# A change to a kernel

A Trainium2 kernel in Tile for eight cores. Each change is traced through the code before it is run; then its result is given, and at the end why.

## The inputs

From the reference program:

~~~python
D_MODEL = 1024
BATCH = 1
SEQ = 256
DEPTH = 2
GRID_W = 64
CTX_LEN = 256
N_MIXERS = 2
RET_HEADS = 4
RET_QK_DIM = D_MODEL // RET_HEADS
RET_V_DIM = 2 * D_MODEL // RET_HEADS
RET_CHUNK = 128
NAT_HEAD_DIM = 32
NAT_HEADS = D_MODEL // NAT_HEAD_DIM
NAT_WIN_ROWS = 8
NAT_WIN_COLS = 16
MLP_HIDDEN = 4 * D_MODEL
ROPE_BASE = 10000.0
LN_EPS = 1e-5
DN_ALPHA = (2.0 * DEPTH) ** 0.25
DN_BETA = (8.0 * DEPTH) ** -0.25
N_RET_LAYERS = (DEPTH + 1) // 2
N_NAT_LAYERS = DEPTH // 2
kernel_name = 'hybrid_retention_natten_dit'
_drawn_inputs = setup_float32
def setup_float32(seed: int = 0) -> dict:
    key = jax.random.key(0)
    ks = jax.random.split(key, 17)
    f32 = jnp.float32
    def nrm(k, shape, scale):
        return jax.random.normal(k, shape, f32) * scale
    qk_w = RET_HEADS * RET_QK_DIM
    v_w = RET_HEADS * RET_V_DIM
    base_decay = jnp.log(-jnp.log(1.0 - 2.0 ** (-5.0 - jnp.arange(RET_HEADS, dtype=f32))))
    return {
        'x': nrm(ks[0], (BATCH, SEQ, D_MODEL), 1.0),
        'c': nrm(ks[1], (BATCH, D_MODEL), 1.0),
        'ctx': nrm(ks[2], (BATCH, CTX_LEN, D_MODEL), 1.0),
        'c_ctx': nrm(ks[3], (D_MODEL,), 1.0),
        'ada_w': nrm(ks[4], (DEPTH, D_MODEL, 6 * D_MODEL), 0.5 * D_MODEL ** -0.5),
        'ada_b': nrm(ks[5], (DEPTH, 6 * D_MODEL), 0.02),
        'ret_w_in': nrm(ks[6], (N_RET_LAYERS, D_MODEL, 2 * qk_w + 2 * v_w), D_MODEL ** -0.5),
        'ret_w_o': nrm(ks[7], (N_RET_LAYERS, v_w, D_MODEL), DN_BETA * v_w ** -0.5),
        'ret_decay': base_decay + nrm(ks[8], (N_RET_LAYERS, 2, RET_HEADS), 0.1),
        'nat_w_in': nrm(ks[9], (N_NAT_LAYERS, D_MODEL, 3 * D_MODEL), D_MODEL ** -0.5),
        'nat_w_o': nrm(ks[10], (N_NAT_LAYERS, D_MODEL, D_MODEL), DN_BETA * D_MODEL ** -0.5),
        'nat_rpb': nrm(ks[11], (N_NAT_LAYERS, NAT_HEADS, 2 * NAT_WIN_ROWS - 1, 2 * NAT_WIN_COLS - 1), 0.1),
        'mlp_w1': nrm(ks[12], (DEPTH, D_MODEL, MLP_HIDDEN), D_MODEL ** -0.5),
        'mlp_w2': nrm(ks[13], (DEPTH, MLP_HIDDEN, D_MODEL), DN_BETA * MLP_HIDDEN ** -0.5),
        'ln_g': 1.0 + nrm(ks[14], (DEPTH, 2, D_MODEL), 0.02),
        'ln_b': nrm(ks[15], (DEPTH, 2, D_MODEL), 0.02),
    }
def setup_float32(seed=0):
    import zlib
    import numpy as np
    out = dict(_drawn_inputs(seed))
    spreads = {}
    factors = {'ada_b': 3.274, 'nat_rpb': 64.0}
    for name, (base, spread) in spreads.items():
        noise = np.random.default_rng([zlib.crc32(name.encode()), seed]).standard_normal(out[name].shape)
        drawn = base * np.exp(spread * noise) if base else spread * noise
        out[name] = jnp.asarray(drawn.astype(out[name].dtype))
    for name, factor in factors.items():
        out[name] = (out[name] * factor).astype(out[name].dtype)
    return out
def setup_inputs():
    return {k: jnp.asarray(v).astype(jnp.bfloat16) for k, v in setup_float32(0).items()}
~~~

## The kernel

This version passes the check below. Parts that the changes do not touch are left out, as marked.

~~~python
import numpy as np
import ml_dtypes
from concourse import mybir, bass
from concourse.libnrt import PhysicalAddress
BF = mybir.dt.bfloat16
F32 = mybir.dt.float32
ALU = mybir.AluOpType
ACT = mybir.ActivationFunctionType
AX = mybir.AxisListType
GROUPS = [list(range(8))]
ALPHA = (2.0 * 2) ** 0.25
EPS = 1e-5
def input_shard_spec():
    c8 = ("core_a", "core_b", "hbm")
    c4 = ("core_a", "core_b")
    return {
# ... lines 17 to 20 left out
        "mlp_w1": (None, None, c8),
# ... lines 22 to 45 left out
def _f32_consts():
# ... lines 47 to 50 left out
    src = (p[:, None] // 16 % 2 == p[None, :] // 64) & (p[:, None] % 16 == p[None, :] % 16)
    q = np.arange(192)
    sre = (q[None, :] // 64 == 1) & (p[:, None] % 16 == q[None, :] % 16)
    return np.concatenate([diff, hm, same / 1024.0, ALPHA * np.eye(128), src / 1024.0, sre / 1024.0], 1).astype(np.float32)
# ... lines 55 to 71 left out
def kernel(tc, ins, outs):
    import contextlib
    nc = tc.nc
    pid = nc.sync.partition_id()
    pid_a = nc.scalar.partition_id()
    jj = pid % 2
    hh = pid // 2
# ... lines 79 to 83 left out
    pad_dram = nc.dram_tensor("rpb_pad", (64, 128), BF)
    with contextlib.ExitStack() as es:
# ... lines 86 to 92 left out
        def bank(shape, dt=F32, nm="bank"):
            return psp.tile(shape, dt, name=nm, tag="bank")
        def after(dma, dep):
            tc.add_manual_dep(dma.ins, dep.ins.name, mybir.DependencyInfo(mybir.DependencyClass.Sync, mybir.DependencyReason.DATA), reason="pace")
            return dma
        V, S_, P_, T_ = nc.vector, nc.scalar, nc.gpsimd, nc.tensor
# ... lines 99 to 105 left out
        V.memset(epsc[:], EPS)
        pad = cst.tile([64, 128], BF, name="pad")
        V.memset(pad[:], 0.0)
        class Block:
            def __init__(self, st, *dsts):
                self.ctx = tc.collective(replica_groups=GROUPS, shared_outs=[d[:] for d in dsts], sems=len(dsts) + 1, stream=st)
                self.cc = self.ctx.__enter__()
                self.dsts, self.n = dsts, 0
            def p2p(self):
                self.passed = self.cc.sems[-1]
                self.told = self.cc.remote_sem_update_broadcast(self.passed).ins
            def swap(self, dst, src):
                arrived = self.cc.sems[self.n]
                self.n += 1
                for arm in tc.SwitchCoreId([mybir.EngineType.Pool], n=128):
# ... lines 121 to 127 stand in the diff
                i = self.cc.remote_dma_broadcast_einops(dst[:] if out is None else out(dst), src, remote_sem=sem, **kw)
                self.cc.wait_inc(sem, i, acquire=[dst[:]])
                if self.n == len(self.dsts):
                    self.ctx.__exit__(None, None, None)
                return dst
            def a2a(self, src, sums=True):
                w = 1028 if sums else 1024
                return self.send(src[:, 0:w].bitcast(F32), out=lambda d: d[:, 0:w].bitcast(F32), rearrange="R (S t) f -> S (R t) f", sizes={"S": 8, "t": 16})
            def half(self, src, n):
                a, b = ((0, 512), (512, 1028))[n]
                return self.send(src[:, a:b].bitcast(F32), out=lambda d: d.bitcast(F32), rearrange="R (S t) f -> S (R t) f", sizes={"S": 8, "t": 16})
            def gather(self, src):
                return self.send(src, out=lambda d: d[:].rearrange("p r j c t -> p r (j c t)"), repeat="R p f -> S p R f")
        def rc_tile(nm, tag):
            return act.tile([128, 1028], BF, name=f"rc{nm}", tag=tag)
        def hT_tile(nm, tag):
# ... lines 144 to 152 stand in the diff
                dsts.append(mf1)
            elif nm[0] == "h":
                dsts += hT_tile(nm[1:], "hT" + nm[1:])
            else:
                rct[nm] = rc_tile(nm, "rc" + nm)
                dsts += [rct[nm][:, 0:512], rct[nm][:, 512:1028]] if nm in ("c0", "m11", "n0", "n1", "f0", "f1") else [rct[nm]]
        xb = Block(0, *dsts, og[0:64], og[64:128])
        xb.p2p()
        cvec = cst.tile([128, 2, 8], BF, name="cvec")
        S_.dma_start(out=cvec[:, 0], in_=ins["c"][0].rearrange("(p k) -> p k", p=128))
        S_.dma_start(out=cvec[:, 1], in_=ins["c_ctx"][:].rearrange("(p k) -> p k", p=128))
        S_.preload_act_table_set("natural_log_exp_and_others")
        adw = [ins["ada_w"][l].rearrange("(p k) n -> p k n", p=128) for l in range(2)]
        aw0a = wts.tile([128, 8, 256], BF, name="aw0a", tag="aw1")
        nc.sync.dma_start(out=aw0a[:], in_=adw[0][:, :, bass.ds(pid * 256, 256)])
        ab0a = cst.tile([128, 2], BF, name="ab0a")
        S_.dma_start(out=ab0a[:], in_=ins["ada_b"][0][bass.ds(pid_a * 256, 256)].rearrange("(b p) -> p b", p=128))
        cid = cst.tile([128, 128], BF, name="cid")
        S_.dma_start(out=cid[:], in_=bfc[:, 0:128])
# ... lines 172 to 177 left out
        nc.sync.dma_start(out=xown[:, 0], in_=ins["x"][0][bass.ds(jj * 128, 128), :])
        nc.sync.dma_start(out=xown[:, 1], in_=ins["ctx"][0][bass.ds(jj * 128, 128), :])
        win = ins["ret_w_in"][0].rearrange("(k p) n -> p k n", p=128)
# ... lines 181 to 186 left out
        V.tensor_scalar(out=th[:], in0=th[:], scalar1=1.0, scalar2=None, op0=ALU.add)
        V.reciprocal(th[:], th[:])
        scv = cst.tile([128, 8, 2], BF, name="scv")
        V.tensor_tensor(out=scv[:].rearrange("p k v -> p v k"), in0=th[:], in1=cvec[:], op=ALU.mult)
        fc = cst.tile([128, 708], F32, name="fc")
        diff, hm, blk, aid = fc[:, 0:128], fc[:, 128:132], fc[:, 132:260], fc[:, 260:388]
        dec = cst.tile([128, 2], BF, name="dec")
        S_.dma_start(out=dec[:], in_=ins["ret_decay"][0].rearrange("a b -> b a").broadcast_to([128, 2]))
        def ada_mm(w, nb):
            ps = bank([128, nb, 2], nm="ps_ada")
            for b in range(nb):
                for k in range(8):
                    T_.matmul(ps[:, b], lhsT=w[:, k, 128 * b:128 * b + 128], rhs=scv[:, k], start=(k == 0), stop=(k == 7))
            return ps
        def ada_send(ps, ab, nb, nm):
            mine = cst.tile([128, 2, nb], F32, name=f"mm{nm}")
            ev = V.tensor_tensor(out=mine[:], in0=ps[:].rearrange("p b v -> p v b"), in1=ab.unsqueeze(1).broadcast_to([128, 2, nb]), op=ALU.add)
            full = xb.send(mine[:], repeat="R p v b -> S p v R b")
            return full[:].rearrange("p v r b -> p v (r b)"), ev
# ... lines 206 to 212 stand in the diff
        after(load_wk(1), ev0)
        nc.sync.dma_start(out=wqk[:, :, 0], in_=win[:, :, bass.ds(hh * 256, 256)])
        wv = wts.tile([128, 8, 512], BF, name="wv", tag="wv")
        nc.sync.dma_start(out=wv[:], in_=win[:, :, bass.ds(hh * 512 + 2048, 512)])
        rope = cst.tile([128, 257], F32, name="rope")
        nc.sync.dma_start(out=rope[:], in_=ropec[bass.ds(jj * 128, 128), :])
        nc.sync.dma_start(out=fc[:, 0:132], in_=f32c[:, 0:132])
        wg = wts.tile([128, 8, 512], BF, name="wg", tag="wg")
        nc.sync.dma_start(out=wg[:], in_=win[:, :, bass.ds(hh * 512 + 4096, 512)])
        cosT = rope[:, 0:128].rearrange("p (r f) -> p r f", r=2).unsqueeze(2).broadcast_to([128, 2, 2, 64])
        sinT = rope[:, 128:256].rearrange("p (r f) -> p r f", r=2).unsqueeze(2).broadcast_to([128, 2, 2, 64])
        J = rope[:, 256:257]
        aw0b = wts.tile([128, 8, 512], BF, name="aw0b", tag="aw1")
# ... lines 226 to 228 left out
        for s in range(2):
            pt = bank([128, 8, 128], BF, nm="ps_xT")
# ... lines 231 to 234 left out
            else:
                S_.copy(xT[:, s], pt[:])
            warm(2)
        nc.sync.dma_start(out=aw0b[:], in_=adw[0][:, :, bass.ds(pid * 512 + 2048, 512)])
        S_.dma_start(out=ab0b[:], in_=ins["ada_b"][0][bass.ds(pid_a * 512 + 2048, 512)].rearrange("(b p) -> p b", p=128))
        warm(4)
        op1 = cst.tile([128, 2, 8], F32, name="op1")
        V.tensor_scalar(out=op1[:], in0=mod0[:, :, 8:16], scalar1=1.0, scalar2=None, op0=ALU.add)
        for s in range(2):
            for k in range(8):
                if k not in (1, 4, 7):
                    V.tensor_scalar(out=hT0[:, s, k], in0=xT[:, s, k], scalar1=op1[:, s, k:k + 1], scalar2=mod0[:, s, k:k + 1], op0=ALU.mult, op1=ALU.add)
# ... lines 247 to 250 left out
        P_.tensor_scalar(out=lam[:], in0=lam[:], scalar1=-1.0, scalar2=None, op0=ALU.mult)
        lf, lb = lam[:, 0:1], lam[:, 1:2]
        sm = cst.tile([128, 12], F32, name="sm")
        P_.tensor_tensor(out=sm[:, 0:1], in0=lf, in1=J, op=ALU.mult)
        P_.tensor_scalar(out=sm[:, 1:2], in0=J, scalar1=-1.0, scalar2=1.0, op0=ALU.mult, op1=ALU.add)
        P_.tensor_tensor(out=sm[:, 1:2], in0=sm[:, 1:2], in1=lb, op=ALU.mult)
        P_.tensor_tensor(out=sm[:, 2:3], in0=sm[:, 0:1], in1=sm[:, 1:2], op=ALU.subtract)
        P_.tensor_tensor(out=sm[:, 3:4], in0=sm[:, 0:1], in1=sm[:, 1:2], op=ALU.add)
        P_.tensor_scalar(out=sm[:, 3:4], in0=sm[:, 3:4], scalar1=128.0, scalar2=None, op0=ALU.mult)
        P_.tensor_scalar(out=sm[:, 4:6], in0=lam[:], scalar1=256.0, scalar2=None, op0=ALU.mult)
        P_.tensor_scalar(out=sm[:, 6:7], in0=J, scalar1=256.0, scalar2=128.0, op0=ALU.mult, op1=ALU.add)
        P_.tensor_scalar(out=sm[:, 7:8], in0=J, scalar1=-256.0, scalar2=384.0, op0=ALU.mult, op1=ALU.add)
        P_.tensor_tensor(out=sm[:, 6:8], in0=sm[:, 6:8], in1=lam[:], op=ALU.mult)
        P_.tensor_scalar(out=sm[:, 8:9], in0=lb, scalar1=-1.0, scalar2=None, op0=ALU.mult)
        nlb = sm[:, 8:9]
        msk = act.tile([128, 2, 2, 128], F32, name="msk", tag="msk")
# ... lines 267 to 269 left out
        P_.tensor_scalar(out=dpos, in0=diff, scalar1=0.0, scalar2=None, op0=ALU.max)
        P_.tensor_scalar(out=dneg, in0=diff, scalar1=0.0, scalar2=None, op0=ALU.min)
        def masks_act():
# ... lines 273 to 278 left out
            S_.activation(msk[:, 1, 0], diff, ACT.Exp, scale=sm[:, 2:3], bias=sm[:, 3:4])
        def masks_pool():
            P_.affine_select(out=e[0], in_=e[0], pattern=[[1, 128]], compare_op=ALU.is_ge, fill=0.0, base=0, channel_multiplier=-1)
            P_.affine_select(out=e[1], in_=e[1], pattern=[[-1, 128]], compare_op=ALU.is_ge, fill=0.0, base=0, channel_multiplier=1)
            P_.tensor_tensor(out=msk[:, 0, 0], in0=e[0], in1=e[1], op=ALU.add)
            P_.tensor_tensor(out=msk[:, 0, 1], in0=e[2], in1=e[3], op=ALU.add)
            P_.tensor_tensor(out=msk[:, 1, 1], in0=e[4], in1=e[5], op=ALU.add)
        qT = act.tile([128, 2, 2, 128], BF, name="qT", tag="qT")
        kT = kv[:, 0:512].rearrange("p (d s t) -> p d s t", d=2, s=2)
        vv = kv[:, 512:1536].rearrange("p (s e) -> p s e", s=2)
        kTp = kvp[:, 0:512].rearrange("p (d s t) -> p d s t", d=2, s=2)
        vvp = kvp[:, 512:1536].rearrange("p (s e) -> p s e", s=2)
        def proj(s, w, n=512, mid=None):
            ps = bank([128, n], nm="ps_proj")
            for k in range(8):
                if mid is not None and k in mid:
                    mid[k]()
                T_.matmul(ps[:], lhsT=hT0[:, s, k], rhs=w[:, k], start=(k == 0), stop=(k == 7))
            return ps
        qkb = act.tile([128, 2, 2, 256], BF, name="qkb", tag="qkb")
        rab = act.tile([128, 2, 256], F32, name="rab", tag="t4d")
        def rope_lat(ps, i):
# ... lines 301 to 304 left out
            first = V.tensor_tensor(out=ra, in0=pv, in1=cosT, op=ALU.mult)
            V.tensor_tensor(out=rb, in0=pv, in1=sinT, op=ALU.mult)
            V.tensor_tensor(out=ov[:, :, 0], in0=ra[:, :, 0], in1=rb[:, :, 1], op=ALU.subtract)
            V.tensor_tensor(out=ov[:, :, 1], in0=ra[:, :, 1], in1=rb[:, :, 0], op=ALU.add)
            return first
        def qk_tr(i, s):
            pt = bank([128, 2, 128], BF, nm="ps_qkT")
            for d in range(2):
                T_.transpose(pt[:, d], qkb[:, s, i, 128 * d:128 * d + 128], ident)
            V.tensor_copy((kT if i else qT)[:, :, s], pt[:])
        psk = proj(0, wqk[:, :, 1], 256)
        ps = proj(1, wqk[:, :, 1], 256)
        S_.activation(qkb[:, 1, 1], ps[:], ACT.Copy)
        psq = proj(0, wqk[:, :, 0], 256)
        ps = proj(1, wqk[:, :, 0], 256)
        S_.copy(qkb[:, 1, 0], ps[:])
# ... lines 321 to 334 stand in the diff
        def silu_gate(ps):
            tg = tmp.tile([128, 512], F32, name="tg")
            S_.activation(tg[:], ps[:], ACT.Exp, scale=-1.0)
            S_.activation(tg[:], tg[:], ACT.Ln, bias=1.0)
            S_.activation(tg[:], tg[:], ACT.Exp, scale=-1.0)
            return tg, ps
# ... lines 341 to 348 stand in the diff
        nc.sync.dma_start(out=cb[:, 128:992], in_=bfc[:, 128:992])
        nc.sync.dma_start(out=fc[:, 132:388], in_=f32c[:, 132:388])
        xr = act.tile([128, 2, 256], BF, name="xr")
        for s in range(2):
            for j in range(2):
                v = ins[("x", "ctx")[s]][0][bass.ds(pid * 16 + 128 * j, 16), :]
                nc.sync.dma_start(out=xr[64 * j:64 * j + 64, s], in_=v.rearrange("t (c f) -> c t f", c=4))
        nc.sync.dma_start(out=fc[:, 388:708], in_=f32c[:, 388:708])
        lng = cst.tile([128, 4, 256], BF, name="lng")
        lnb = cst.tile([128, 4, 256], BF, name="lnb")
        def load_ln(n):
            for j in range(2):
                for t_, nm in ((lng, "ln_g"), (lnb, "ln_b")):
                    v = ins[nm].rearrange("a b (c f) -> c (a b) f", c=4)
                    src = v[:, n].unsqueeze(1).broadcast_to([4, 16, 256]) if n < 3 else v[:, n].unsqueeze(0).broadcast_to([16, 4, 256])
                    P_.dma_start(out=t_[64 * j:64 * j + 64, n], in_=src)
        load_ln(0)
        load_ln(1)
# ... lines 367 to 376 stand in the diff
            if dep is not None:
                after(d, dep)
            w2.append(w)
        aw1 = wts.tile([128, 8, 768], BF, name="aw1", tag="aw1b")
        def load_aw1(a, b):
            return nc.sync.dma_start(out=aw1[:, a:b], in_=adw[1][:, a:b, bass.ds(pid * 768, 768)])
        load_w1(0)
        def mod_rows(l, parts, gates):
            mb = cst.tile([128, 64], BF, name=f"modbf{l}")
            for o, a in parts:
                V.tensor_copy(mb[:, o:o + 16].rearrange("p (n u c) -> p n c u", n=2, u=2), a.rearrange("p (n c u) -> p n c u", n=2, u=2))
            o, a = gates
            V.tensor_copy(mb[:, o:64].rearrange("p (v n i) -> p v n i", n=2, i=8), a)
            return mb
        def mod_rows2(l, mb):
            pt = bank([64, 128], BF, nm="ps_modT")
            T_.transpose(pt[:], mb[:], ident)
            rows = cst.tile([64, 128], BF, name=f"modrows{l}")
            V.tensor_copy(rows[:], pt[:])
            return rows
        def row_pair(rows, x):
            ps = bank([128, 2, 2, 128], nm="ps_rows")
# ... lines 399 to 402 left out
        def gate_mm(rows, r):
            pss = []
            for n in range(2):
                ps = bank([128, 4, 128], nm="ps_gate")
                for i in range(4):
                    T_.matmul(ps[:, i], lhsT=ident[0:64, r + 4 * n + i:r + 4 * n + i + 1].broadcast_to([64, 128]), rhs=rows[:], start=True, stop=True)
                pss.append(ps)
            return pss
        def gate_cp(pss, nm, tag=None):
            t_ = cst.tile([128, 1024], BF, name=nm, tag=tag or nm)
            for n in range(2):
                S_.copy(t_[:, 512 * n:512 * n + 512], pss[n][:].rearrange("p i f -> p (i f)"))
            return t_
        def gate_row(rows, r, nm, tag=None):
            return gate_cp(gate_mm(rows, r), nm, tag)
        def sel_e(c, j):
            o = 128 + 112 - (64 * j + 16 * c)
            return cb[:, o:o + 128]
        def sel_c(c):
            o = 368 + 48 - 16 * c
            return cb[:, o:o + 128]
        def row_sum(t, n):
            return t[:, 1024 + 2 * n:1026 + 2 * n].bitcast(F32)
        def row_sums(t):
            return t[:, 1024:1028].bitcast(F32)
        def sel_r(j):
            return fc[:, 388:516] if j is None else fc[:, 516 + 64 - 64 * j:516 + 192 - 64 * j]
# ... lines 430 to 448 stand in the diff
                self.ps = None
                self.tot = act.tile([128, 4], F32, name=f"tot{nm}")
                self.mv = [act.tile([128, 1], F32, name=f"mv{nm}{i}") for i in range(2)]
                self.pm = None
                self.bf = bf
            def pre(self):
                nm = self.nm
                self.axs = act.tile([128, 2], F32, name=f"axs{nm}")
                P_.memset(self.axs[:, 1:2], 0.0)
                j_ = tmp.tile([128, 256], BF, name="axj")
                V.tensor_scalar(out=j_[:], in0=self.ax, scalar1=ALPHA, scalar2=0.0, op0=ALU.mult, op1=ALU.add, accum_out=self.axs[:, 0:1])
            def begin(self):
                self.ps = bank([128, 256], nm="ps_red")
                if self.sums:
                    self.pm = bank([128, 3], nm="ps_st")
# ... lines 464 to 469 left out
            def add(self, rc, sel, selr, last):
# ... lines 471 to 474 left out
            def s1(self):
                tot = self.tot
                if not self.sums:
                    V.tensor_reduce(out=self.mv[0][:], in_=self.ps[:], axis=AX.X, op=ALU.add)
                sq = tmp.tile([128, 256], BF, name="sqs")
                S_.activation(sq[:], self.ps[:], ACT.Square, accum_out=self.mv[1][:])
                if self.sums:
                    V.tensor_scalar(out=tot[:, 0:1], in0=self.pm[:, 0:1], scalar1=self.pm[:, 1:2], scalar2=None, op0=ALU.add)
                    V.tensor_scalar(out=tot[:, 1:2], in0=tot[:, 0:1], scalar1=tot[:, 0:1], scalar2=-1.0, op0=ALU.mult, op1=ALU.mult)
            def s2(self):
                if not self.sums:
                    self.pm = bank([128, 3], nm="ps_st")
                    T_.matmul(self.pm[:, 0:1], lhsT=blk, rhs=self.mv[0][:], start=True, stop=True)
                T_.matmul(self.pm[:, 2:3], lhsT=blk, rhs=self.mv[1][:], start=True, stop=True)
            def s3(self):
                tot = self.tot
                if not self.sums:
                    V.tensor_copy(tot[:, 0:1], self.pm[:, 0:1])
                    V.tensor_scalar(out=tot[:, 1:2], in0=tot[:, 0:1], scalar1=tot[:, 0:1], scalar2=-1.0, op0=ALU.mult, op1=ALU.mult)
                V.tensor_scalar(out=tot[:, 2:3], in0=self.pm[:, 2:3], scalar1=tot[:, 1:2], scalar2=0.0, op0=ALU.add, op1=ALU.max)
                rstd_chain(tot[:, 3:4], tot[:, 2:3])
            def n1(self, A):
                self.t_ = tmp.tile([128, 256], F32, name="lnt")
                V.scalar_tensor_tensor(out=self.t_[:], in0=self.ps[:], scalar=self.tot[:, 0:1], in1=A, op0=ALU.subtract, op1=ALU.mult)
            def n2(self, B):
                self.hb = act.tile([128, 256], BF, name=f"hb{self.nm}", tag=f"hb{self.ti}")
                for u in range(2):
                    f = slice(128 * u, 128 * u + 128)
                    V.scalar_tensor_tensor(out=self.hb[:, f], in0=self.t_[:, f], scalar=self.tot[:, 3:4], in1=B[:, f], op0=ALU.mult, op1=ALU.add)
            def resid(self, li):
                nm = self.nm
                z = act.tile([128, 256], F32, name=f"z{nm}", tag=f"z{self.ti}")
                V.tensor_scalar(out=z[:], in0=self.ps[:], scalar1=self.tot[:, 0:1], scalar2=self.tot[:, 3:4], op0=ALU.subtract, op1=ALU.mult)
                P_.tensor_tensor(out=z[:], in0=z[:], in1=lng[:, li], op=ALU.mult)
                P_.tensor_tensor(out=z[:], in0=z[:], in1=lnb[:, li], op=ALU.add)
                return z[:]
            def tr(self):
                self.pt = [bank([128, 128], BF, nm="ps_hT") for u in range(2)]
                for u in range(2):
                    T_.transpose(self.pt[u][:], self.hb[:, 128 * u:128 * u + 128], ident)
            def send(self, block):
                hT = []
                for u in range(2):
                    hs = act.tile([128, 128], BF, name=f"hs{self.nm}{u}")
                    self.ev = V.tensor_copy(hs[:], self.pt[u][:])
                    hT.append(block.gather(hs[:]))
                return hT
        onT, rst, on, omv = [], [], [], []
        def o_stats(s):
            st = act.tile([128, 6], F32, name=f"ost{s}")
# ... lines 525 to 534 stand in the diff
            on.append(o_)
        def on_tr(s):
            pt = bank([128, 4, 128], BF, nm="ps_onT")
            for e4 in range(4):
                T_.transpose(pt[:, e4], on[s][:, 128 * e4:128 * e4 + 128], ident)
            o_ = act.tile([128, 4, 128], BF, name=f"onT{s}", tag=f"PT{s}")
            S_.copy(o_[:], pt[:])
            onT.append(o_)
        def ab(nm, pair, li, mid=None):
            a_ = cst.tile([128, 256], F32, name=f"A{nm}", tag=f"A{nm[-1]}")
            b_ = cst.tile([128, 256], F32, name=f"B{nm}", tag=f"B{nm[-1]}")
            V.scalar_tensor_tensor(out=a_[:], in0=pair[:, 1], scalar=1.0, in1=lng[:, li], op0=ALU.add, op1=ALU.mult)
            if mid is not None:
                mid()
            V.scalar_tensor_tensor(out=b_[:], in0=pair[:, 1], scalar=1.0, in1=lnb[:, li], op0=ALU.add, op1=ALU.mult)
            V.tensor_tensor(out=b_[:], in0=b_[:], in1=pair[:, 0], op=ALU.add)
            return a_, b_
        po = []
        def o_mm(s):
            ps = bank([128, 512], nm="ps_o")
            if s == 0:
                seq = [(0, 0, vv[:, 0]), (0, 1, vv[:, 1]), (1, 0, vvp[:, 0]), (1, 1, vvp[:, 1])]
            else:
                seq = [(0, 2, vv[:, 1]), (1, 2, vvp[:, 1])]
            for n, (o, b, v_) in enumerate(seq):
# ... lines 560 to 579 stand in the diff
            ps = bank([128, 512], nm="ps_y")
            for e4 in range(4):
                if mid is not None and e4 == 2:
                    mid()
                T_.matmul(ps[:], lhsT=onT[s][:, e4], rhs=wo[:, e4, 512 * n:512 * n + 512], start=(e4 == 0), stop=(e4 == 3))
            return ps
        def y_ev(s, n, ps):
            return V.scalar_tensor_tensor(out=ys[s][:, 512 * n:512 * n + 512], in0=ps[:], scalar=rst[s][:], in1=gt1[s][:, 512 * n:512 * n + 512], op0=ALU.mult, op1=ALU.mult, accum_out=row_sum(ys[s], n) if s == 0 else None)
        for n in range(2):
# ... lines 589 to 598 stand in the diff
        for r in range(4):
            nc.sync.dma_start(out=pad[16 * r:16 * r + 16, 48:79], in_=ins["nat_rpb"][0][:, 7 - r:11 - r, :])
        nc.sync.dma_start(out=pad_dram[:, :], in_=pad[:])
        hT1, ax1 = [None] * 2, [None] * 2
        rp0 = row_pair(rows0, 0)
        lc[0].begin()
        gt2 = [gate_row(rows0, 40, "g2_0")]
        lc[0].add(rcs[0], sel_c, sel_r(None), True)
        AB0 = [ab("00", rp0, 0, lc[0].s1)]
        on_tr(1)
        gmm = gate_mm(rows0, 56)
        lc[0].s2()
        gt2.append(gate_cp(gmm, "g2_1"))
        rp1 = row_pair(rows0, 2)
        lc[0].s3()
        gmm = gate_mm(rows0, 48)
        lc[0].n1(AB0[0][0][:])
        lc[0].n2(AB0[0][1][:])
        gt1.append(gate_cp(gmm, "g1_1"))
        psy0 = y_mm(1, 0, lc[0].tr)
        hT1[0] = lc[0].send(xb)
        load_ln(3)
        psy1 = y_mm(1, 1)
        y_ev(1, 0, psy0)
# ... lines 623 to 629 stand in the diff
        def load_nw(i, dep=None):
            d = nc.sync.dma_start(out=nw[:, i], in_=nwin[:, :, bass.ds(pid * 128 + 1024 * i, 128)])
            if dep is not None:
                after(d, dep)
        load_nw(1)
        ax1[0] = lc[0].resid(0)
        AB0.append(ab("01", rp1, 0))
        lc[1].begin()
        def rhs_k(hT, kk):
            return hT[kk // 4][:, :, :, kk % 4, :].rearrange("p r j t -> p j r t")
        def fblk(kk):
            return 2 * (kk % 4) + kk // 4
        def mlp1(l, hT, uT, m, mid=None):
            ps = bank([128, 2, 8, 16], nm="ps_u")
            for kk in range(8):
                if mid is not None and kk == 4:
                    mid()
                T_.matmul(ps[:], lhsT=w1[l][:, fblk(kk), 128 * m:128 * m + 128], rhs=rhs_k(hT, kk), start=(kk == 0), stop=(kk == 7))
            return square_relu(ps, uT, m)
        def square_relu(ps, uT, m):
# ... lines 650 to 652 left out
            return V.tensor_tensor(out=uT[:, m].rearrange("p j r t -> p (j r t)"), in0=ru[:], in1=ru[:], op=ALU.mult)
        def mlp1_halves(l, hT, uT, mids):
            ps = [bank([128, 2, 8, 16], nm="ps_u") for m in range(4)]
            for u in range(2):
                for m in range(4):
                    if (u, m) in mids:
                        mids[u, m]()
                    for kk in range(4 * u, 4 * u + 4):
                        T_.matmul(ps[m][:], lhsT=w1[l][:, fblk(kk), 128 * m:128 * m + 128], rhs=rhs_k(hT, kk), start=(kk == 0), stop=(kk == 7))
                    if u == 1:
                        square_relu(ps[m], uT, m)
        def mlp2_mm(l, uT, j, mid=None):
            ps = [bank([128, 512], nm="ps_y2") for n in range(2)]
            for n, ms in ((0, (0, 1, 2)), (1, (0, 1, 2)), (0, (3,)), (1, (3,))) if j == 0 else ((0, (0, 1, 2, 3)), (1, (0, 1, 2, 3))):
                if mid is not None and ms == (3,) and n == 0:
# ... lines 668 to 671 left out
        def mlp2_ev(ps, ys, j, gt, sums=True, halves=False):
            for n in range(2):
                if not sums:
                    ev = V.tensor_tensor(out=ys[:, j, 512 * n:512 * n + 512], in0=ps[n][:], in1=gt[:, 512 * n:512 * n + 512], op=ALU.mult)
                    continue
                ev = V.scalar_tensor_tensor(out=ys[:, j, 512 * n:512 * n + 512], in0=ps[n][:], scalar=1.0, in1=gt[:, 512 * n:512 * n + 512], op0=ALU.mult, op1=ALU.mult, accum_out=row_sum(ys[:, j], n))
                if halves:
                    xb.half(ys[:, j], n)
# ... lines 680 to 686 left out
        qz = act.tile([128, 4, 256], BF, name="qz", tag="msk")
        P_.memset(qz[:], 0.0)
        ones = cst.tile([128, 128], BF, name="ones")
        P_.memset(ones[:], 1.0)
        uT = [new_u("0"), new_u("1")]
        ysm = [new_ys("m00", "t4b"), new_ys("m01", "t4a")]
        def lc1a():
            lc[1].add(rcs[1], sel_c, sel_r(None), True)
            lc[1].s1()
        def lc1():
            lc[1].s2()
            lc[1].s3()
            lc[1].n1(AB0[1][0][:])
            lc[1].n2(AB0[1][1][:])
# ... lines 701 to 704 left out
        lc[1].tr()
        hT1[1] = lc[1].send(xb)
        mlp2_ev(ps0, ysm[0], 0, gt2[0], False)
        rcm[0][0] = xb.a2a(ysm[0][:, 0], False)
        ev01 = mlp2(0, uT[0], ysm[0], 1, gt2[0], False)
        rcm[0][1] = xb.a2a(ysm[0][:, 1], False)
        ax1[1] = lc[1].resid(0)
        pada = ada_mm(aw1, 6)
        mm1 = cst.tile([128, 2, 6], F32, name="mm1")
        V.tensor_tensor(out=mm1[:], in0=pada[:].rearrange("p b v -> p v b"), in1=ab1[:].unsqueeze(1).broadcast_to([128, 2, 6]), op=ALU.add)
        xb.send(mm1[:], repeat="R p v b -> S p v R b")
        mod1 = mf1[:].rearrange("p v r b -> p v (r b)")
        biasr = act.tile([128, 2, 4, 4, 64], BF, name="biasr", tag="t4e")
        for r in range(4):
            src = bass.AP(pad_dram, r * 16 * 128, [[1, 64], [128, 16], [1, 64]])
            d = nc.sync.dma_start(out=biasr[64 * (r % 2): 64 * (r % 2) + 64, r // 2].rearrange("p h i k -> p (h i) k"), in_=src)
            if r == 0:
                after(d, ev01)
        def bias_mask(j):
            b = biasr[:, j].rearrange("p h i k -> p (h i) k")
            P_.tensor_tensor(out=b, in0=b, in1=neg, op=ALU.add)
        le = [LN("e0", ax1[0], 0), LN("e1", ax1[1], 1, sums=True)]
        hT2 = [None] * 2
        mb1 = mod_rows(1, [(0, mod1[:, 0, 0:16]), (16, mod1[:, 1, 0:16]), (32, mod1[:, 0, 24:40])],
# ... lines 729 to 732 left out
        nc.sync.dma_start(out=nwo[:], in_=ins["nat_w_o"][0])
        mlp1(0, hT1[1], uT[1], 1)
        m2 = []
        mlp1(0, hT1[1], uT[1], 2, lambda: m2.append(mod_rows2(1, mb1)))
# ... lines 737 to 739 left out
        for j in range(2):
            le[0].add(rcm[0][j], lambda c, j=j: sel_e(c, j), sel_r(j), j == 1)
        le[0].s1()
        def le0():
# ... lines 744 to 746 left out
            le[1].pre()
# ... lines 748 to 753 left out
        hT2[0] = le[0].send(xb)
        mlp2_ev(pse, ysm[1], 0, gt2[1])
        rcm[1][0] = xb.a2a(ysm[1][:, 0])
# ... lines 757 to 759 left out
        AB1.append(ab("11", rp11, 1))
        bias_mask(1)
        ax2 = le[0].resid(1)
        kN = act.tile([128, 2, 256], BF, name="kN", tag="qT")
        vN = act.tile([128, 4, 4, 33], BF, name="vN", tag="S")
        P_.memset(vN[:, :, :, 32:33], 1.0)
        qs = act.tile([128, 256], BF, name="qs")
        def nat_proj(i, s, mid=None, at=0):
            ps = bank([128, 2, 8, 16], nm="ps_nat")
            for kk in range(8):
                if kk == at and mid is not None:
# ... lines 771 to 773 left out
        def nat_v(s, ps=None):
            ps = nat_proj(2, s) if ps is None else ps
            vT = tmp.tile([128, 256], BF, name="vT")
            S_.copy(vT[:], ps)
            return vT
        def nat_vt(s, vT, eng):
            pt = bank([128, 2, 128], BF, nm="ps_vT")
# ... lines 781 to 790 left out
        def score(j, hp, s, mid=None):
            ps = bank([128, 2, 256], nm="ps_sn")
            for i in range(2):
                h = 2 * hp + i
                if mid is not None and i == 1:
# ... lines 796 to 808 left out
        def ptr(j, hp, s, eng):
            pt = bank([128, 4, 128], BF, nm="ps_pT")
# ... lines 811 to 814 left out
            if eng is not S_:
                eng.tensor_copy(PT[:], pt[:])
            else:
                S_.copy(PT[:], pt[:])
# ... lines 819 to 821 left out
        def diag(j, hp):
            dg = act.tile([128, 2, 128], BF, name=f"dg{j}{hp}")
            V.tensor_tensor(out=dg[:], in0=ident.unsqueeze(1).broadcast_to([128, 2, 128]), in1=nmb[:, j, 2 * hp:2 * hp + 2].unsqueeze(2).broadcast_to([128, 2, 128]), op=ALU.mult)
            return dg
        def score_t(j, hp, dg):
            ps = bank([128, 2, 2, 128], nm="ps_st")
# ... lines 828 to 831 left out
        def pv(j, hp, s):
            if (j, s) not in pso:
                pso[j, s] = bank([128, 4, 33], nm="ps_on")
# ... lines 835 to 841 left out
        ol = act.tile([128, 2, 4, 33], F32, name="ol", tag="kv")
        def comb(j):
            V.tensor_tensor(out=cmb[:, j], in0=nmb[:, j], in1=nmx[:, j, 0], op=ALU.subtract)
            S_.activation(cmb[:, j], cmb[:, j], ACT.Exp)
        rs = act.tile([128, 2, 4], F32, name="rs")
        def weigh(j):
            V.tensor_tensor(out=ol[:, j], in0=pso[j, 0][:], in1=cmb[:, j].unsqueeze(2).broadcast_to([128, 4, 33]), op=ALU.mult)
        def nat_o1(j):
            V.tensor_tensor(out=ol[:, j], in0=ol[:, j], in1=pso[j, 1][:], op=ALU.add)
            V.reciprocal(rs[:, j], ol[:, j, :, 32])
            ob = act.tile([128, 128], BF, name=f"ob{j}")
            V.tensor_tensor(out=ob[:].rearrange("p (h d) -> p h d", h=4), in0=ol[:, j, :, 0:32], in1=rs[:, j].unsqueeze(2).broadcast_to([128, 4, 32]), op=ALU.mult)
            return ob
        def nat_o2(j, ob):
            pt = bank([128, 128], BF, nm="ps_obT")
            T_.transpose(pt[:], ob[:], ident)
            oT = act.tile([128, 128], BF, name=f"oT{j}")
            (S_.copy if j == 0 else V.tensor_copy)(oT[:], pt[:])
            return oT
        def nat_out_mm(oT):
            pss = [bank([128, 512], nm="ps_yn") for n in range(2)]
# ... lines 863 to 865 left out
        def nat_out_ev(j, pss):
            S_.activation(ysn[:, j, 0:512], pss[0][:], ACT.Copy, accum_out=row_sum(ysn[:, j], 0))
            xb.half(ysn[:, j], 0)
            V.tensor_scalar(out=ysn[:, j, 512:1024], in0=pss[1][:], scalar1=1.0, scalar2=0.0, op0=ALU.mult, op1=ALU.add, accum_out=row_sum(ysn[:, j], 1))
            xb.half(ysn[:, j], 1)
            rcn[j] = rct[f"n{j}"]
        pairs = [(0, 0), (0, 1), (1, 0), (1, 1)]
        def e1_add(j):
            le[1].add(rcm[1][j], lambda c, j=j: sel_e(c, j), sel_r(j), j == 1)
# ... lines 875 to 882 left out
        S_.activation(qs[:], psq, ACT.Copy, scale=32 ** -0.5)
        psk = nat_proj(1, 0, le[1].s2, 1)
        le[1].s3()
        S_.copy(kN[:, 0], psk)
# ... lines 887 to 893 left out
        g1n = gate_cp(g1p, "g1n", "g1_0")
        le[1].tr()
        hT2[1] = le[1].send(xb)
# ... lines 897 to 905 left out
        P_.tensor_tensor(out=nwo[:], in0=nwo[:], in1=g1n[:], op=ALU.mult)
        psk, psv = [bank([128, 2, 8, 16], nm="ps_nat") for i in range(2)]
# ... lines 908 to 913 left out
        ln.pre()
# ... lines 915 to 968 left out
        for j in range(2):
            ln.add(rcn[j], lambda c, j=j: sel_e(c, j), sel_r(j), j == 1)
# ... lines 971 to 978 left out
        hT3 = ln.send(xb)
        g2n = gate_row(rows1, 56, "g2n", "g1_1")
        ax3 = ln.resid(2)
        lf_ = LN("f", ax3, 0)
        lf_.pre()
# ... lines 984 to 994 left out
        def fin_begin(j):
            h = slice(64 * j, 64 * j + 64)
            fps.append(bank([128, 256], nm="ps_f"))
            fpm.append(bank([128, 4], nm="ps_fst"))
# ... lines 999 to 1008 left out
        def fin_stats(j):
# ... lines 1010 to 1012 left out
            S_.activation(sq[h], fps[j][h], ACT.Square, accum_out=fmv[h])
            V.tensor_scalar(out=t_[h, 0:1], in0=m[h, 0:1], scalar1=m[h, 1:2], scalar2=axm[h], op0=ALU.add, op1=ALU.add)
            V.tensor_scalar(out=t_[h, 1:2], in0=t_[h, 0:1], scalar1=t_[h, 0:1], scalar2=-1.0, op0=ALU.mult, op1=ALU.mult)
# ... lines 1016 to 1018 left out
        def fin_norm(j):
            h = slice(64 * j, 64 * j + 64)
            m, t_ = fpm[j], ftot
            V.tensor_scalar(out=t_[h, 2:3], in0=m[h, 2:3], scalar1=t_[h, 1:2], scalar2=0.0, op0=ALU.add, op1=ALU.max)
# ... lines 1023 to 1025 left out
            V.scalar_tensor_tensor(out=x[h], in0=fps[j][h], scalar=t_[h, 0:1], in1=lng[h, 3], op0=ALU.subtract, op1=ALU.mult)
            return x
        def fin_send(j, x):
            h, t_ = slice(64 * j, 64 * j + 64), ftot
            V.scalar_tensor_tensor(out=fhb[h], in0=x[h], scalar=t_[h, 3:4], in1=lnb[h, 3], op0=ALU.mult, op1=ALU.add)
            xb.send(fhb[h], repeat="R p f -> S p R f")
        rc3 = []
        for j in range(2):
            mlp2(1, u3, ys3, j, g2n, halves=True)
            rc3.append(rct[f"f{j}"])
# ... lines 1036 to 1049 left out
~~~

## The check

Each version is built for the chip and then run in the instruction-level simulator with its race detector on. The run must end, and the outputs must be finite and agree with the reference within bounds. A version can fail by a data race, a semaphore race, a deadlock, NaN or inf, wrong values, a read of memory that it has not written, or a refusal by the build. The simulator fills memory that was never written with NaN and refuses most reads of bytes that still belong to an earlier tile. Tile gives a tile its slot at its first write; tiles of one tag take their slots in the order in which the code first writes them, while other ready work may be reordered; a deadlock over slots is found when the kernel is built.

## Change 1, to the kernel above

~~~diff
--- before.py
+++ after.py
@@ -121,7 +121,9 @@
                     pa = PhysicalAddress.from_phys(arm.pa.phys ^ 1)
                     self.cc.remote_dma(dst, src, remote_sem=arrived, pid=pa.pnc, routing_id=arm.pa.rid, dma_engine_mask=0xFFFF)
                 self.cc.wait_inc(arrived, 16, acquire=[dst])
-                self.cc.wait_inc(self.passed, self.told.remote_sem_inc(), acquire=[dst])
+                if self.told is not None:
+                    self.cc.wait_inc(self.passed, self.told.remote_sem_inc(), acquire=[dst])
+                    self.told = None
             def send(self, src, out=None, **kw):
                 dst, sem = self.dsts[self.n], self.cc.sems[self.n]
                 self.n += 1
@@ -144,9 +146,9 @@
             return [act.tile([128, 8, 2, 4, 16], BF, name=f"hT{nm}{u}", tag=f"{tag}{u}") for u in "ab"]
         mf1 = cst.tile([128, 2, 8, 6], F32, name="mf1")
         og = act.tile([128, 8, 256], BF, name="og")
-        kvp = act.tile([128, 1536], BF, name="kvp")
+        kvp = act.tile([128, 1540], BF, name="kvp")
         mf0 = [cst.tile([128, 2, 8, nb], F32, name=f"mf0{nb}") for nb in (2, 4)]
-        dsts = [mf0[0], kvp, mf0[1]]
+        dsts = [mf0[0], kvp[:, 0:512], kvp[:, 512:1540], mf0[1]]
         rct = {}
         for nm in ("c0", "hc0", "c1", "hc1", "m00", "m01", "mf", "he0", "m10", "m11", "he1", "n0", "n1", "hn", "f0", "f1"):
             if nm == "mf":
@@ -206,7 +208,7 @@
         warm(11)
         ps = ada_mm(aw0a, 2)
         mod0, ev0 = ada_send(ps, ab0a[:], 2, "0a")
-        kv = act.tile([128, 1536], BF, name="kv", tag="kv")
+        kv = act.tile([128, 1540], BF, name="kv", tag="kv")
         ij = cst.tile([64, 12, 2, 4, 16], BF, name="ij")
         for j in range(2):
             P_.tensor_copy(ij[:, :, j], ident[0:64, 0:48].rearrange("p (g c) -> p g c", c=4).unsqueeze(3).broadcast_to([64, 12, 4, 16]))
@@ -321,14 +323,21 @@
         rope_lat(psk, 1)
         rope_lat(psq, 0)
         ps = proj(0, wv[:])
-        S_.copy(vv[:, 0], ps[:])
+        vs, vsp = [t[:, 1536:1540].bitcast(F32) for t in (kv, kvp)]
+        S_.activation(vv[:, 0], ps[:], ACT.Copy, accum_out=vs[:, 0:1])
         qk_tr(1, 0)
         qk_tr(1, 1)
+        xb.swap(kvp[:, 0:512], kv[:, 0:512])
         masks_act()
         ps = proj(1, wv[:])
-        evkv = V.tensor_copy(vv[:, 1], ps[:])
-        xb.swap(kvp[:], kv[:])
+        evkv = V.tensor_scalar(out=vv[:, 1], in0=ps[:], scalar1=1.0, scalar2=0.0, op0=ALU.mult, op1=ALU.add, accum_out=vs[:, 1:2])
+        xb.swap(kvp[:, 512:1540], kv[:, 512:1540])
         masks_pool()
+        vm = act.tile([128, 2, 2, 2], BF, name="vm")
+        def v_sums(o, v):
+            P_.tensor_copy(vm[:, o, :, 0], v)
+            P_.tensor_tensor(out=vm[:, o, :, 1], in0=v, in1=vm[:, o, :, 0], op=ALU.subtract)
+        v_sums(0, vs)
         qk_tr(0, 0)
         qk_tr(0, 1)
         sg = act.tile([128, 2, 512], F32, name="sg", tag="t4d")
@@ -341,8 +350,20 @@
         def silu_mul(s, t):
             V.tensor_tensor(out=sg[:, s], in0=t[0][:], in1=t[1][:], op=ALU.mult)
         g0 = silu_gate(proj(0, wg[:]))
+        S = act.tile([128, 2, 3, 128], BF, name="S", tag="S")
+        def scores(o, kt):
+            ps = bank([128, 3, 128], nm="ps_s")
+            for d in range(2):
+                T_.matmul(ps[:, 0], lhsT=kt[:, d, 0], rhs=qT[:, d, 0], start=(d == 0), stop=(d == 1))
+            for d in range(2):
+                T_.matmul(ps[:, 1:3].rearrange("p a b -> p (a b)"), lhsT=kt[:, d, 1], rhs=qT[:, d].rearrange("p a b -> p (a b)"), start=(d == 0), stop=(d == 1))
+            V.scalar_tensor_tensor(out=S[:, o, 0:2], in0=ps[:, 0:2], scalar=1.0 / 16.0, in1=msk[:, o], op0=ALU.mult, op1=ALU.mult)
+            V.scalar_tensor_tensor(out=S[:, o, 2], in0=ps[:, 2], scalar=1.0 / 16.0, in1=msk[:, o, 0], op0=ALU.mult, op1=ALU.mult)
+        scores(0, kT)
+        scores(1, kTp)
         pada = ada_mm(aw0b, 4)
         mod0b, ev0b = ada_send(pada, ab0b[:], 4, "0b")
+        v_sums(1, vsp)
         wo = wts.tile([128, 4, 1024], BF, name="wo", tag="wo")
         for i, dep in enumerate((evkv, ev0b)):
             after(nc.sync.dma_start(out=wo[:, 2 * i:2 * i + 2], in_=ins["ret_w_o"][0].rearrange("(e p) n -> p e n", p=128)[:, 2 * i:2 * i + 2]), dep)
@@ -367,10 +388,14 @@
         w1, w2 = [], []
         def load_w1(l, dep=None):
             w = wts.tile([128, 8, 512], BF, name=f"w1_{l}", tag=("w10", "wqk")[l])
+            w1.append(w)
+            if l == 0:
+                load_w1h(0)
+                return
             d = nc.sync.dma_start(out=w[:], in_=ins["mlp_w1"][l].rearrange("(k p) n -> p k n", p=128))
-            if dep is not None:
-                after(d, dep)
-            w1.append(w)
+            after(d, dep)
+        def load_w1h(u):
+            return nc.sync.dma_start(out=w1[0][:, 4 * u:4 * u + 4], in_=ins["mlp_w1"][0].rearrange("(k p) n -> p k n", p=128)[:, 4 * u:4 * u + 4])
         def load_w2(l, dep=None):
             w = wts.tile([128, 4, 1024], BF, name=f"w2_{l}", tag=("w20", "wv")[l])
             d = nc.sync.dma_start(out=w[:], in_=ins["mlp_w2"][l].rearrange("(e p) n -> p e n", p=128))
@@ -430,19 +455,7 @@
         def rstd_chain(out, var):
             S_.activation(out, var, ACT.Ln, bias=epsc[:])
             S_.activation(out, out, ACT.Exp, scale=-0.5)
-        S = act.tile([128, 2, 3, 128], BF, name="S", tag="S")
-        def scores(o, kt):
-            ps = bank([128, 3, 128], nm="ps_s")
-            for d in range(2):
-                T_.matmul(ps[:, 0], lhsT=kt[:, d, 0], rhs=qT[:, d, 0], start=(d == 0), stop=(d == 1))
-            for d in range(2):
-                T_.matmul(ps[:, 1:3].rearrange("p a b -> p (a b)"), lhsT=kt[:, d, 1], rhs=qT[:, d].rearrange("p a b -> p (a b)"), start=(d == 0), stop=(d == 1))
-            V.scalar_tensor_tensor(out=S[:, o, 0:2], in0=ps[:, 0:2], scalar=1.0 / 16.0, in1=msk[:, o], op0=ALU.mult, op1=ALU.mult)
-            V.scalar_tensor_tensor(out=S[:, o, 2], in0=ps[:, 2], scalar=1.0 / 16.0, in1=msk[:, o, 0], op0=ALU.mult, op1=ALU.mult)
-        scores(0, kT)
-        scores(1, kTp)
         m0v = mod0b.rearrange("p v (n i) -> p v n i", n=4)
-        mb0 = mod_rows(0, [(0, mod0b[:, 0, 8:24]), (16, mod0b[:, 1, 8:24])], (32, m0v[:, :, 0::3]))
         class LN:
             def __init__(self, nm, ax, ti, bf=False, sums=False):
                 self.nm, self.ax, self.ti, self.sums = nm, ax, ti, sums
@@ -525,10 +538,17 @@
             V.bn_stats(out=st[:], in_=po[s][:])
             mv = act.tile([128, 2], F32, name=f"omv{s}")
             V.bn_aggr(out=mv[:], in_=st[:])
-            omv.append(mv)
             r_ = act.tile([128, 1], F32, name=f"orstd{s}")
             rstd_chain(r_[:], mv[:, 1:2])
             rst.append(r_)
+        def o_mean(s):
+            m = bank([128, 2], nm="ps_om")
+            seq = [(o, b, b) for o in range(2) for b in range(2)] if s == 0 else [(o, 2, 1) for o in range(2)]
+            for n, (o, b, t) in enumerate(seq):
+                T_.matmul(m[:], lhsT=S[:, o, b], rhs=vm[:, o, t], start=(n == 0), stop=(n == len(seq) - 1))
+            mu = act.tile([128, 1], F32, name=f"omu{s}")
+            V.tensor_scalar(out=mu[:], in0=m[:, 0:1], scalar1=m[:, 1:2], scalar2=1.0 / 512.0, op0=ALU.add, op1=ALU.mult)
+            omv.append(mu)
         def on_mul(s):
             o_ = act.tile([128, 512], BF, name=f"on{s}", tag=f"PT{2 + s}")
             V.scalar_tensor_tensor(out=o_[:], in0=po[s][:], scalar=omv[s][:, 0:1], in1=sg[:, s], op0=ALU.subtract, op1=ALU.mult)
@@ -560,20 +580,16 @@
                 T_.matmul(ps[:], lhsT=S[:, o, b], rhs=v_, start=(n == 0), stop=(n == len(seq) - 1))
             po.append(ps)
         silu_mul(0, g0)
-        gt1, rws = [], []
-        def head0():
-            o_mm(0)
-            o_stats(0)
-        psg = proj(1, wg[:], 512, {4: head0, 6: lambda: rws.append(mod_rows2(0, mb0))})
-        rows0 = rws[0]
+        gt1 = []
+        o_mean(0)
+        o_mm(0)
         on_mul(0)
-        o_mm(1)
-        on_tr(0)
+        mb0 = mod_rows(0, [(0, mod0b[:, 0, 8:24]), (16, mod0b[:, 1, 8:24])], (32, m0v[:, :, 0::3]))
+        psg = proj(1, wg[:], 512, {5: lambda: on_tr(0)})
+        rows0 = mod_rows2(0, mb0)
+        o_stats(0)
+        gt1.append(gate_row(rows0, 32, "g1_0"))
         lc = [LN(f"c{s}", xr[:, s], s, bf=True, sums=(s == 0)) for s in range(2)]
-        lc[0].pre()
-        gt1.append(gate_row(rows0, 32, "g1_0"))
-        g1 = silu_gate(psg)
-        o_stats(1)
         rcs = []
         ys = [act.tile([128, 1028], BF, name=f"ys{s}", tag=f"uT{s}") for s in range(2)]
         def y_mm(s, n, mid=None):
@@ -589,10 +605,15 @@
             evy0 = y_ev(0, n, y_mm(0, n))
             xb.half(ys[0], n)
         rcs.append(rct["c0"])
+        lc[0].pre()
+        o_mean(1)
+        o_mm(1)
+        g1 = silu_gate(psg)
         silu_mul(1, g1)
         on_mul(1)
-        after(load_aw1(0, 4), evy0)
-        load_aw1(4, 6)
+        o_stats(1)
+        after(load_w1h(1), evy0)
+        load_aw1(0, 4)
         load_ln(2)
         ab1 = cst.tile([128, 6], BF, name="ab1")
         nc.sync.dma_start(out=ab1[:], in_=ins["ada_b"][1][bass.ds(pid * 768, 768)].rearrange("(b p) -> p b", p=128))
@@ -623,7 +644,7 @@
         evy1 = y_ev(1, 1, psy1)
         rcs.append(xb.a2a(ys[1], False))
         load_w2(0, evy1)
-        load_aw1(6, 8)
+        load_aw1(4, 8)
         nwin = ins["nat_w_in"][0].rearrange("(k p) n -> p k n", p=128)
         nw = wts.tile([128, 3, 8, 128], BF, name="nw", tag="wg")
         nwo = wts.tile([128, 1024], BF, name="nwo", tag="wo")
~~~

### Trace

1. Hunks in order.
 - `swap`: the `passed` wait runs only while `told` is set.
 - `kvp` grows from 1536 to 1540 columns. `dsts` names it as two slices.
 - `kv` grows to 1540.
 - The V projections gain accumulator outputs `vs`. The single swap becomes two. `vm` and `v_sums` are new.
 - `S` and `scores` move ahead of `ada_mm(aw0b, 4)`.
 - `load_w1` for layer 0 is split into halves.
 - `scores` and `mb0` leave their old place.
 - `o_mean` is new, and `omv` now holds its result.
 - The head of the output stage is reordered.
 - The second w1 half and `aw1` are loaded in a new order.

2. Slot order in the block. Do the sends consume `dsts` in list order? `dsts` starts mf0[0], kvp[:, 0:512], kvp[:, 512:1540], mf0[1]. The calls are `ada_send(...,"0a")` at n=0, the k swap at n=1, the v swap at n=2 and `ada_send(...,"0b")` at n=3. The last call gets mf0[1] with nb=4, as required. `sems=len(dsts) + 1` grows with the list, so `sems[-1]` remains separate from every arrival semaphore. The exit test sits in `send`, and the final operation is a send of `og`, so the longer list still closes.

3. Semaphores of the two swaps. Each swap has its own `arrived`, and each waits for 16 from one remote DMA. The `passed` semaphore receives one broadcast from `p2p`. The first swap waits for it and sets `self.told = None`, so the second cannot ask for the same increments twice. No wait is shared between two DMAs in flight.

4. Could the two-way exchange hang? Every core sends k, waits for k, sends v and waits for v. The k send depends on `qk_tr(1, 0)` and `qk_tr(1, 1)`, the v send on `evkv` and the ScalarE copy. Neither depends on data from the partner's later send. `scores(1, kTp)` needs the k arrival, and `v_sums(1, vsp)` needs the v arrival. All edges run from an earlier send to a later use in the same code order on each core.

5. Source and destination bytes. `vs` is kv columns 1536:1540, which is two fp32 words at byte 3072, a multiple of 4. ScalarE writes `vs[:, 0:1]` and VectorE writes `vs[:, 1:2]`. The v swap is issued after both and sends columns 512:1540, so all 1028 columns are written before the DMA reads them. The k swap reads 0:512, disjoint from the V writes. `vsp` lies in the second destination slice, acquired by the second swap before `v_sums(1, vsp)`.

6. The second swap carries fp32 words under a bf16 access pattern. Does that matter? `a2a` and `half` bitcast such rows to F32, while `swap` does not. Read as bf16, the low half of an fp32 word has an all-ones exponent about once in 256, so NaN patterns among 256 words per core are likely. A same-dtype copy moves the bytes unchanged, and the only arithmetic reader is `vsp`, which is bitcast to F32. Corruption does not follow. Whether a check judges copied bf16 patterns is not settled by the printed lines, and the Trainium skill does not say. This is the main residual risk.

7. Accumulator operands. `S_.activation(..., ACT.Copy, accum_out=...)` and `V.tensor_scalar(... mult, add, accum_out=...)` are the forms `nat_out_ev` has, with fp32 accumulators in SBUF. The Pool operations in `v_sums` read SBUF only, so the PSUM ban on GpSimd is respected. `vm[:, o, :, 0]` is the bf16 high part and `vm[:, o, :, 1]` the remainder; the second operation reads the first's output at the same partitions.

8. The mean. Row means of S^T·v equal S^T·(row sums of v)/512. For s=0 the `o_mean` pairs are (0,0,0), (0,1,1), (1,0,0), (1,1,1), matching vv[:,0], vv[:,1], vvp[:,0], vvp[:,1] in `o_mm`. For s=1 they are (0,2,1) and (1,2,1), matching vv[:,1] and vvp[:,1]. Output [128,2] holds high and low parts; the evacuation adds them and multiplies by 1/512. It has one PSUM tensor and one PSUM pointer scalar, and the skill's PSUM page excludes pointer scalars from the one-tensor-input limit. The sum is taken before v is rounded to bf16, which shifts the mean by a small rounding term.

9. Moved scores. `qT` comes from `qk_tr(0, 0)` and `qk_tr(0, 1)`, both before. `msk` is filled by `masks_act` and `masks_pool`, also before. `S` is defined before every new user.

10. Names and order in the head. `omv[0]` is appended before `on_mul(0)`, and `silu_mul(0, g0)` before that. `on_tr(0)` at k=5 finds `on[0]`. `rst[0]` comes from `o_stats(0)` ahead of the first `y_ev`. For s=1 the order `o_mean`, `o_mm`, `silu_mul`, `on_mul`, `o_stats` fills all lists before `on_tr(1)` and `y_ev(1, 0, psy0)`. `lc[0].pre()` still precedes `lc[0].begin()`.

11. PSUM slots. The g0 bank is held across two score banks and the `pada` bank. Later `psg` spans `on_tr(0)`, `mod_rows2`, two gate banks, two y banks, `o_mean(1)` and `o_mm(1)`. Short-lived banks drain through VectorE or ScalarE operations that need no later bank, and po[0] is released by `o_stats(0)`. At no point do all held banks wait on a later first write. The interrupted `psg` accumulation has its own bank, so the transposes cannot clear its bits.

12. Weights. `load_w1h(0)` covers k 0:4 and `load_w1h(1)` covers 4:8, both ahead of the first `mlp1`. `aw1` is loaded 0:4 and 4:8, complete before `ada_mm(aw1, 6)`. `load_w1(1, ...)` now needs a dep; its call is left out and cannot be judged.

13. Space: kv and kvp grow 8 bytes per partition each, and `vm` takes 16 bytes before padding. Small.

14. Weighing. Order, semaphores, shapes and the algebra close. The riskiest new access is the v swap with fp32 sums under bf16, closed for values by `t[:, 1536:1540].bitcast(F32)`. The forecast is a pass; NaN reported on that copy is the likeliest way to be wrong.

Verdict before the run: it passes the check (chance of passing: 62 in 100).

### Result

The version produced NaN or inf.

~~~text
concourse.bass_interp.WorkerFailure: Worker process crashed during simulation: 1 (exit code 1), 2 (exit code 1), 3 (exit code 1), 6 (exit code 1), 7 (exit code 1), 8 (exit code 1)
Worker 1 raised bass_rust.NonfiniteError: kv_212 has 1 nan elements, 0.0007599708171206226%
(The other workers' errors are in this exception's `raised`, and on stderr.)
~~~

## Trying a fix

Step 6 found it: sums as bf16 in the v swap. kv_212 is kv. The printed 0.00075997% is one NaN in 128 × 1028 = 131584, the size of `kv[:, 512:1540]`. The copy inside `swap` needs the F32 view on both operands, as `half` has.

~~~diff
--- before.py
+++ after.py
@@ -120,5 +120,5 @@
                 for arm in tc.SwitchCoreId([mybir.EngineType.Pool], n=128):
                     pa = PhysicalAddress.from_phys(arm.pa.phys ^ 1)
-                    self.cc.remote_dma(dst, src, remote_sem=arrived, pid=pa.pnc, routing_id=arm.pa.rid, dma_engine_mask=0xFFFF)
+                    self.cc.remote_dma(dst.bitcast(F32), src.bitcast(F32), remote_sem=arrived, pid=pa.pnc, routing_id=arm.pa.rid, dma_engine_mask=0xFFFF)
                 self.cc.wait_inc(arrived, 16, acquire=[dst])
                 if self.told is not None:
~~~

Each sum is now judged as one finite fp32 word; each pair of finite bf16 values also forms a finite word, since its exponent comes from the upper value. Counts 512 and 1028 are even and both slices start on 4-byte boundaries. Bytes, semaphores and `acquire` stay unchanged. The left risks are how `remote_dma` takes a bitcast destination, and a later fault in the reordered head that the early stop hid. Chance of passing: 85 in 100.

The patched version passed the check.

The run confirms that viewing the words as fp32 clears the finiteness stop, and no later fault showed in the simulator; the patched version was not run on a chip. The same bytes move under the same semaphores, so the patch only quiets the check, and it gives up no overlap and no part of the change. It also recasts the k swap, which carries no sums; bitcasts in the v call alone are another place.

## Why change 1 failed

The rule is that a copy's operand is judged for finiteness in the dtype of the view through which it is read. It comes from the message, read with the bitcasts in `a2a` and `half`. Before the change `swap` carried bf16 values only, so its raw `dst` and `src` named their true dtype.

On a chip only the checker objects: a same-dtype copy moves the bytes, and `vsp` reads them through `bitcast(F32)`.

The trace in hindsight. Step 6 found the place and the right odds, and left open whether a copied pattern is judged. Step 14 then closed it for values with `t[:, 1536:1540].bitcast(F32)`, a line that protects the later reader and not the operand of the copy, and forecast a pass. About one expected NaN pattern per core, beside the bitcasts that step 6 itself saw in `a2a` and `half`, should have outweighed that pass.

Step 4 is also false where it has each core wait for k before sending v: `wait_inc`, as `swap` calls it here, only declares a count, and later accesses to the acquired buffer wait. Its conclusion on hangs survives that. Step 3 makes the same slip where it says that the first swap waits for `passed`; that the second swap does not claim those increments again still holds. Step 11 asserts the PSUM slots without a count, and the number of banks in the pool is not printed. The patched version shares those lines and passed.

To carry over. When fp32 words are packed into a bf16 tile, check the dtype in which every copy and remote DMA names those bytes, as well as the final reader: the simulator judges the copy's operand in the dtype of the view through which it is read.
